# A change to a kernel

A Trainium2 kernel in Tile. Each change is traced through the code before it is run; then its result is given, and at the end why.

## The inputs

From the reference program:

~~~python
D_MODEL = 1024
BATCH = 1
SEQ = 512
DEPTH = 1
MEM_LEN = 256
D_MIX = D_MODEL
SSD_DIM = D_MIX // 2
SSD_HEAD_DIM = 64
SSD_HEADS = SSD_DIM // SSD_HEAD_DIM
SSD_GROUPS = 2
SSD_STATE = 64
CONV_K = 4
CHUNK = 128
SB_DIM = D_MIX - SSD_DIM
SB_HEAD_DIM = 64
SB_HEADS = SB_DIM // SB_HEAD_DIM
Q_BLOCK = 128
XA_HEADS = 4
XA_HEAD_DIM = 128
XA_DIM = XA_HEADS * XA_HEAD_DIM
D_FF = 4 * D_MODEL
EPS = 1e-5
GN = SSD_GROUPS * SSD_STATE
CONV_DIM = SSD_DIM + 2 * GN
IN_DIM = SSD_DIM + CONV_DIM + SSD_HEADS + 3 * SB_DIM
DEPTH_2 = 2
CHUNK_2 = 64
N_META = 16
N_MIXERS = 2
EPS_2 = 1e-6
GLA_HEADS = 4
GLA_KEY = D_MODEL // 2
GLA_DK = GLA_KEY // GLA_HEADS
GLA_DV = D_MODEL // GLA_HEADS
GLA_GATE_RANK = 16
GLA_TAU = 16.0
GLA_IN = 2 * GLA_KEY + 2 * D_MODEL
ATT_HEADS = 8
ATT_HEAD_DIM = D_MODEL // ATT_HEADS
KV_LATENT = 256
IDX_HEADS = 8
IDX_DIM = 64
TOPK_MAX = 256
DSA_IN = ATT_HEADS * ATT_HEAD_DIM + KV_LATENT + IDX_HEADS * IDX_DIM + IDX_DIM + IDX_HEADS
REL_BUCKETS = 32
def setup_inputs(seed=0):
    out = dict(first_inputs(seed))
    for name, value in second_inputs(seed + 1).items():
        if name != "x":
            out[name + "_2"] = value
    return out
def setup_inputs(seed=0):
    import zlib
    import numpy as np
    out = dict(_drawn_inputs(seed))
    spreads = {}
    factors = {'norm_xa_g': 8.0, 'norm_mem_g': 6.289, 'dsa_g_kv_2': 4.302}
    for name, (base, spread) in spreads.items():
        noise = np.random.default_rng([zlib.crc32(name.encode()), seed]).standard_normal(out[name].shape)
        drawn = base * np.exp(spread * noise) if base else spread * noise
        out[name] = __import__('jax').numpy.asarray(drawn.astype(out[name].dtype))
    for name, factor in factors.items():
        out[name] = (out[name] * factor).astype(out[name].dtype)
    return out
~~~

## The kernel

This version passes the check below. Parts that the changes do not touch are left out, as marked.

~~~python
import heapq
from contextlib import ExitStack
import numpy as np
import concourse.bass as bass
import concourse.tile as tile
from concourse import mybir
F32 = mybir.dt.float32
F32R = mybir.dt.float32r
AF = mybir.ActivationFunctionType
OP = mybir.AluOpType
PSUM = bass.MemoryType.PSUM
P = 128
D = 1024
KD = 8
T1 = 512
META = 16
T2 = 528
NEG = -float(2.0**100)
XR = [(16, 528)]
FR = [(0, 272), (272, 528)]
DFF2 = 2816
NF2 = DFF2 // P
_GLA_ORDER = [
    (x[0], int(x[1])) for x in "q0 v0 v1 q1 k0 v2 v3 k1 q2 v4 v5 k2 q3 v6 v7 k3".split()
]
def _tiles():
    out = []
    def a_tile(w, ks, n, cb=0, rb=0):
        for k in ks:
            out.append((w, rb + k * P, cb + n * P))
    def b_rows(w, ks, cb, rb=0):
        for k in ks:
            for n in range(4):
# ... lines 34 to 40 stand in the diff
    for p in range(3):
        a_tile("w_in", r8, p, q)
        a_tile("w_in", r8, p, k)
    b_rows("w_in", r8, v)
    a_tile("w_in", r8, 3, q)
    a_tile("w_in", r8, 3, k)
    for n in r8:
        a_tile("w_out", range(4), n)
    for n in range(4):
        a_tile("w_xk", r8, n)
    b_rows("w_xv", r8, 0)
    for n in r8:
        a_tile("w_out", range(4), n, 0, 512)
    for n in range(4):
        a_tile("w_xq", r8, n)
    b_rows("w_xo", range(4), 0)
    for n in range(4, 8):
        a_tile("w_xo", range(4), n)
    for h in range(2):
        for f in range(16):
            a_tile("w_ff1", r8, 16 * h + f)
        for n in r8:
            a_tile("w_ff2", range(16), n, 0, 2048 * h)
    for what, h in _GLA_ORDER:
# ... lines 65 to 97 left out
for _n, _c in [
    ("norm_mix_g", 8), ("norm_xa_g", 8), ("norm_mem_g", 8), ("norm_ff_g", 8), ("final_g", 8),
    ("conv_w", 24), ("conv_b", 6), ("ssd_norm_g", 4), ("sb_norm_g", 4), ("d_skip", 4),
    ("norm_mix_2a", 8), ("norm_mix_2b", 8), ("norm_ffn_2a", 8), ("norm_ffn_2b", 8),
    ("norm_final_2", 8), ("gla_b_a", 4), ("gla_g_out", 8), ("dsa_g_kv", 2),
    ("dt_bias", 8), ("a_log", 8),
# ... lines 104 to 107 left out
def _consts():
# ... lines 109 to 115 left out
    nm = np.where((t < META) & (t != META - 1) | (t >= META) & ((t - META) % 64 != 63), 1.0, 0.0)
    nm = np.broadcast_to(nm.astype(np.float32)[None], (P, T2))
    return np.concatenate([ident, tri, ones, sbm, ssm, ssm, ssm, ssm, nm], axis=1)
# ... lines 119 to 126 left out
NORMS = {
    "mix": (14, 1, 3),
    "ss": (7, 4, 0),
    "mm": (6, 2, 0),
    "sb": (10, 3, 0),
# ... lines 132 to 139 left out
class Sched:
    def __init__(self):
# ... lines 142 to 144 left out
        self.live = set()
    def spawn(self, gen, delay=0.0):
        self.seq += 1
        self.live.add(self.seq)
        heapq.heappush(self.heap, (self.now + delay, self.seq, gen))
        return self.seq
    def _step(self):
# ... lines 152 to 157 left out
        except StopIteration:
            self.live.discard(s)
    def tick(self):
        while self.heap and self.heap[0][0] <= self.now:
            self._step()
    def finish(self, *tasks):
        while any(t in self.live for t in tasks):
            self._step()
class Kern:
    def __init__(self, ctx, tc, d, out):
        self.ctx, self.tc, self.nc, self.d, self.out = ctx, tc, tc.nc, d, out
        self.sc = Sched()
        self.sc.tc = tc
# ... lines 171 to 175 left out
    def mm(self, out, lhsT, rhs, start, stop):
        n = 1
        for s in rhs.shape[1:]:
            n *= s
        cost = max(0.107, n / 2400.0) if rhs.dtype == F32R else max(0.107, n / 600.0)
        self.sc.now += cost
        i = self.nc.tensor.matmul(out, lhsT, rhs, start=start, stop=stop)
        if self.behind is not None:
            self.tc.add_manual_dep(
                i.ins,
                self.behind.name,
                mybir.DependencyInfo(mybir.DependencyClass.NoSync, mybir.DependencyReason.DATA),
                reason="order",
            )
        return i.ins
    def mm3(self, out, lhs, rhs, start, stop):
        self.mm(out, lhs[0], rhs[0], start, False)
        self.mm(out, lhs[0], rhs[1], False, False)
        self.mm(out, lhs[1], rhs[0], False, stop)
    def tr(self, out, in_, n=P):
        self.sc.now += 0.107
        return self.nc.tensor.transpose(out, in_, self.ident[:n, :n]).ins
    def ps_d(self):
        self.uid += 1
        return self.psum.tile([P, 512], F32, tag="d", name=f"pd{self.uid}", bufs=4)
    def ps_s(self):
        self.uid += 1
        return self.psum.tile([P, 512], F32, tag="s", name=f"pss{self.uid}", bufs=4)
    def tmp(self, bufs=3):
        self.uid += 1
        return self.per.tile([P, T2], F32, tag="tmp", name=f"tmp{self.uid}", bufs=bufs)
    def til(self, pool, shape, tag, bufs=1, dt=F32):
        self.uid += 1
        return pool.tile(list(shape), dt, tag=tag, name=f"{tag}_{self.uid}", bufs=bufs)
    def cv(self, name, i=0, n=1):
        o, c = _COLS[name]
        assert i + n <= c
        return self.cols[:, o + i : o + i + n]
    def hi(self, out, in_, scale=1.0):
        self.nc.scalar.activation(out, in_, AF.Copy, scale=scale)
    def lo(self, out, in_, hi, eng=None):
        (eng or self.nc.vector).tensor_sub(out, in_, hi.bitcast(F32))
    def split(self, hi, lo, in_, eng=None):
        self.hi(hi, in_)
        self.lo(lo, in_, hi, eng)
    def split_g(self, hi, lo, in_, g):
        ins = self.nc.scalar.activation(hi, in_, AF.Copy, scale=g)
        self.nc.vector.scalar_tensor_tensor(lo, in_, g, hi.bitcast(F32), op0=OP.mult, op1=OP.subtract)
# ... lines 224 to 236 left out
        hi = self.til(self.per, [P, 512], "whi", 3, F32R)
        lo = self.til(self.per, [P, 512], "wlo", 3, F32R)
# ... lines 239 to 258 left out
        hi, lo = self.w_split[h]
        self.w_i += width
        return hi[:, s * P : (s + width) * P], lo[:, s * P : (s + width) * P]
    def dense(self, w, rhs, ranges, ps=None, first=True, last=True):
# ... lines 263 to 265 left out
        for k, (hi, lo) in enumerate(rhs):
# ... lines 267 to 273 left out
    def dense_b(self, w, lhs, blocks):
        ps = [self.ps_d() for _ in blocks]
        nk = len(lhs)
        for k2 in range(0, nk, 2):
            W = [self.w_next(w, 4) for _ in range(2)]
            for (c0, c1), p in zip(blocks, ps):
                for k in (k2, k2 + 1):
                    hi, lo = lhs[k]
                    wh, wl = W[k - k2]
                    m = c1 - c0
                    self.mm(p[:m], hi[:, c0:c1], wh, k == 0, False)
                    self.mm(p[:m], hi[:, c0:c1], wl, False, False)
                    self.mm(p[:m], lo[:, c0:c1], wh, False, k == nk - 1)
                self.sc.tick()
        return [(p[: c1 - c0], c0, c1) for (c0, c1), p in zip(blocks, ps)]
    class Norm:
        pass
    def norm_new(self, c0, c1):
        n = Kern.Norm()
        n.c0, n.c1, n.acc, n.done, n.queue, n.read, n.task, n.acc2 = c0, c1, None, False, [], False, None, False
        return n
    def norm_add(self, n, src, scale=1.0, last=False):
# ... lines 296 to 299 left out
        elif n.acc is None:
            while self.owner is not None and not self.owner.read:
                assert self.owner.task in self.sc.live
# ... lines 303 to 305 left out
            nc.scalar.activation(n.acc[:, n.c0 : n.c1], src, AF.Square, scale=scale)
        else:
            sq = self.til(self.per, [P, T2], "nsq", 2)
            nc.scalar.activation(sq[:, n.c0 : n.c1], src, AF.Square, scale=scale)
            eng = nc.vector if last else nc.gpsimd
            eng.tensor_add(n.acc[:, n.c0 : n.c1], n.acc[:, n.c0 : n.c1], sq[:, n.c0 : n.c1])
    def norm_fin(self, n, dim, eps, wait, urg, bc=True):
        nc = self.nc
        if n.c0 == 0 and n.c1 == T2:
            blocks = [(16 + P * i, P) for i in range(4)] + [(0, META)]
# ... lines 316 to 318 left out
        pc = self.ps_s()
        for i, (a, _) in enumerate(blocks):
            ins = self.mm(pc[:, i : i + 1], n.acc[:, a : a + P], self.ones[:, 0:1], True, True)
        if urg & 1:
            self.urgent = ins
        n.read = True
        ms = self.til(self.per, [P, 5], "nms", 2)
        nc.vector.tensor_scalar(ms[:, :nb], pc[:, :nb], 1.0 / dim, eps, op0=OP.mult, op1=OP.add)
        n.col = self.til(self.per, [P, 5], "ncol", 3)
        nc.gpsimd.tensor_tensor(n.col[:, :nb], ms[:, :nb], self.mhalf[:, :nb], op=OP.pow)
        if bc:
            yield wait
# ... lines 331 to 334 left out
        n.done = True
# ... lines 336 to 338 left out
    def bcast(self, out, blocks, col):
        pb = self.ps_s()
        a0 = blocks[0][0]
        w = 0
        for i, (a, m) in enumerate(blocks):
            src = col[:, i : i + 1].to_broadcast([P, P])
            if m < P:
                pm = self.ps_s()
                ins = self.tr(pm[:, :P], src)
                self.nc.scalar.copy(out[:, a : a + m], pm[:, :m])
            else:
                ins = self.tr(pb[:, a - a0 : a - a0 + P], src)
                w += P
        self.nc.scalar.copy(out[:, a0 : a0 + w], pb[:, :w])
        return ins
    def norm_go(self, n, dim, eps, key):
        delay, wait, urg = NORMS[key]
        n.task = self.sc.spawn(self.norm_fin(n, dim, eps, wait, urg), delay)
    def after(self, n, fn, cap=2):
        if n.done:
            fn()
            return
        n.queue.append(fn)
        if len(n.queue) >= cap:
            self.sc.finish(n.task)
    def start(self):
# ... lines 365 to 377 left out
        nc.sync.dma_start(self.hT[0][:, META:], d["xT"][0:P])
        nc.sync.dma_start(self.cols, d["cols"])
        for k in range(1, KD):
            nc.sync.dma_start(self.hT[k][:, META:], d["xT"][k * P : (k + 1) * P])
# ... lines 382 to 390 left out
        self.trir, self.sbmr, self.ssmr = self.cr[:, 256:384], self.cr[:, 384:512], self.cr[:, 512:1024]
# ... lines 392 to 396 left out
    def start2(self):
        nc, d = self.nc, self.d
        nc.scalar.copy(self.cr[:, 0:256], self.cf[:, 0:256])
        for i in range(2):
            t = self.tmp()
            w = (384, 384)[i]
            nc.sync.dma_start(t[:, :w], d["cst"][:, 256 + T2 + 384 * i : 256 + T2 + 384 * i + w])
            nc.scalar.copy(self.cr[:, 256 + 384 * i : 256 + 384 * i + w], t[:, :w])
        for k in range(KD):
            nc.sync.dma_start(self.hT[k][:, :META], d["metaT"][k * P : (k + 1) * P])
# ... lines 407 to 420 left out
    def narrow(self, t, rhs, ranges, ps=None):
        ps = ps or [self.ps_d() for _ in ranges]
        for k, (hi, lo) in enumerate(rhs):
            for (c0, c1), p in zip(ranges, ps):
                self.mm(p[: t.shape[2], : c1 - c0], t[:, k, :], hi[:, c0:c1], k == 0, False)
                self.mm(p[: t.shape[2], : c1 - c0], t[:, k, :], lo[:, c0:c1], False, k == KD - 1)
            self.sc.tick()
        return [(p[:, : c1 - c0], c0, c1) for (c0, c1), p in zip(ranges, ps)]
    def narrow_nat(self, pool, ps, n, name):
        nc = self.nc
        r = self.tmp()
        nc.scalar.copy(r[:, :512], ps[:, :512])
        yield 1.0
        pt = self.ps_s()
        for i in range(4):
            self.tr(pt[:, P * i : P * (i + 1)], r[:, P * i : P * (i + 1)])
        v = pt.rearrange("p (b c) -> p b c", b=4)
        a = self.til(pool, [P, 4, n], name)
        nc.scalar.copy(a, v[:, :, 32 : 32 + n])
        nc.vector.tensor_add(a, v[:, :, 0:n], a)
        setattr(self, name, a)
    def bcol(self, ap, n):
        return ap.rearrange("p (a o) -> p a o", o=1).to_broadcast([ap.shape[0], ap.shape[1], n])
    def mixer(self):
        nc, sc = self.nc, self.sc
        es_mix, es_ssd, es_sb = ExitStack(), ExitStack(), ExitStack()
        mix = self.pool(es_mix, "mix")
        ssd = self.pool(es_ssd, "ssd", "right")
        X = slice(META, T2)
        def mslot():
            return self.til(mix, [P, 512], "m", 18, F32R)
        self.mslot = mslot
        xs = self.xs_new()
        nm = self.norm_new(META, T2)
        for k in range(KD):
            ins = self.split_g(xs[k][0][:, X], xs[k][1][:, X], self.hT[k][:, X], self.cv("norm_mix_g", k))
            if k == 0:
                self.w_adv(0)
        with self.tc.issue_after(ins.ins):
            for k in range(KD):
                self.norm_add(nm, self.hT[k][:, X], last=k == KD - 1)
            self.start2()
        self.norm_go(nm, D, 1e-5, "mix")
# ... lines 464 to 493 stand in the diff
            nc.vector.scalar_tensor_tensor(t[:, :512], ps, scale, nm.b[:, X], op0=OP.mult, op1=OP.mult)
            hi, lo = mslot(), mslot()
            self.split(hi, lo, t[:, :512], self.lo_eng)
            return hi, lo
        def ev_heads(ps, scale):
            t = self.tmp()
            nc.vector.scalar_tensor_tensor(t[:, :512], ps, scale, nm.b[:, X], op0=OP.mult, op1=OP.mult)
            out = []
            for x in range(2):
                r, o = slice(64 * x, 64 * x + 64), slice(64 - 64 * x, 128 - 64 * x)
                hi, lo = mslot(), mslot()
                nc.gpsimd.memset(hi[o].bitcast(F32), 0.0)
                nc.gpsimd.memset(lo[o].bitcast(F32), 0.0)
                self.split(hi[r], lo[r], t[r, :512], self.lo_eng)
                out.append((hi, lo))
            return out
        def pair(p):
            ((ps, _, _),) = self.dense("w_in", xs, XR)
            q = ev_heads(ps, 0.125)
            ((ps, _, _),) = self.dense("w_in", xs, XR)
            k = ev_q(ps, 1.0)
            qk.append((q, k))
        sc.finish(nm.task)
# ... lines 517 to 534 stand in the diff
        es_ssd2.close()
        es_ssd.close()
        sb = self.pool(es_sb, "sb", "right")
        vv = []
# ... lines 539 to 551 stand in the diff
            self.split_g(ys[i][0][:, X], ys[i][1][:, X], y4[:, i, :], self.cv("ssd_norm_g", i))
        sc.finish(nss.task)
        def ev_out(n, ps, nb):
            t = self.tmp()
            nc.vector.tensor_mul(t[:, X], ps, nb[:, X])
            nc.gpsimd.tensor_add(self.hT[n][:, X], self.hT[n][:, X], t[:, X])
        for n in range(KD):
            ((ps, _, _),) = self.dense("w_out", ys, XR)
            ev_out(n, ps, nss.b)
        M = 256
        ms = self.xs_new()
        nmm = self.norm_new(0, M)
        nmm.acc2 = True
        for k in range(KD):
            t = self.tmp()
            nc.sync.dma_start(t[:, :M], self.d["memT"][k * P : (k + 1) * P])
            self.split_g(ms[k][0][:, :M], ms[k][1][:, :M], t[:, :M], self.cv("norm_mem_g", k))
            self.norm_add(nmm, t[:, :M], last=k == KD - 1)
        self.norm_go(nmm, D, 1e-5, "mm")
        mk, mv = [], []
        mks = []
        def ev_mk(n, ps):
            t = self.tmp()
            nc.vector.tensor_mul(t[:, :M], ps, nmm.b[:, :M])
            if n % 2 == 0:
                mks.append((mslot(), mslot()))
            e = slice(M * (n % 2), M * (n % 2) + M)
            hi, lo = mks[-1][0][:, e], mks[-1][1][:, e]
            self.split(hi, lo, t[:, :M])
            mk.append((hi, lo))
# ... lines 582 to 585 left out
        for ps, c0, c1 in self.dense_b("w_xv", ms, [(0, P), (P, M)]):
            i = c0 // P
            hi, lo = mslot(), mslot()
            nc.scalar.activation(hi, ps, AF.Copy, scale=nmm.col[:, i : i + 1])
            nc.vector.scalar_tensor_tensor(lo, ps, nmm.col[:, i : i + 1], hi.bitcast(F32), op0=OP.mult, op1=OP.subtract)
            mv.append((hi, lo))
        sc.finish(tsb)
        self.norm_go(nsb, 512, 1e-5, "sb")
        os_ = [(mslot(), mslot()) for _ in range(4)]
        for p in range(4):
            self.split_g(os_[p][0], os_[p][1], self.sb_of[p], self.cv("sb_norm_g", p))
# ... lines 597 to 599 left out
        sc.finish(nsb.task)
        xs = self.xs_new_lazy()
        nxa = self.norm_new(META, T2)
        osl = [(_Off(a), _Off(b)) for a, b in os_]
        for n in range(KD):
            ((ps, _, _),) = self.dense("w_out", osl, XR)
            ev_out(n, ps, nsb.b)
            if n >= 1:
                self.resid(n - 1, X, nxa, xs, "norm_xa_g")
        self.resid(KD - 1, X, nxa, xs, "norm_xa_g")
# ... lines 610 to 615 left out
        def ev_xq(h, ps):
            t = self.tmp()
            nc.vector.tensor_mul(t[:, :512], ps, nxa.b[:, X])
            hi, lo = self.til(xa, [P, 512], "xqh", 4, F32R), self.til(xa, [P, 512], "xql", 4, F32R)
            self.split(hi, lo, t[:, :512])
            tasks.append(sc.spawn(self.xa_head(xa, h, (hi, lo), mk[h], pT[h], mv, ot), 0.8))
        for h in range(4):
            ((ps, _, _),) = self.dense("w_xq", xs.tiles, XR)
            self.after(nxa, lambda h=h, ps=ps: ev_xq(h, ps), 3)
        xs = self.xs_new_lazy()
        nff = self.norm_new(META, T2)
        def ev_xo(n, ps):
            nc.vector.tensor_add(self.hT[n][:, X], ps, self.hT[n][:, X])
            self.resid(n, X, nff, xs, "norm_ff_g")
        ps = [self.ps_d() for _ in range(4)]
        for h in range(4):
            sc.finish(tasks[h])
            hi, lo = ot[h]
            for n in range(4):
                self.mm3(ps[n], self.w_next("w_xo"), (hi[:, X], lo[:, X]), h == 0, h == 3)
                sc.tick()
        for n in range(KD):
            if n >= 4:
                ((p, _, _),) = self.dense("w_xo", ot, XR)
# ... lines 640 to 645 left out
        return xs, nff
    def xs_new_lazy(self):
        o = Kern.Norm()
        o.tiles = []
        return o
    def resid(self, n, rng, norm, xs, g):
        (t,) = self.xs_new(1)
        self.split_g(t[0][:, rng], t[1][:, rng], self.hT[n][:, rng], self.cv(g, n))
        xs.tiles.append(t)
        self.norm_add(norm, self.hT[n][:, rng], last=n == KD - 1)
    def xa_head(self, pool, h, q, k, pT, mv, ot):
        nc = self.nc
        sc = 128.0**-0.5
        st = []
        for u in range(3):
            if u < 2:
                lg = self.ps_s()
                for jj in range(2):
                    j = 2 * u + jj
                    self.mm3(
# ... lines 666 to 672 left out
                nc.vector.reduce_max(mx, lg.rearrange("p (a b) -> p a b", a=2), axis=mybir.AxisListType.X)
                nm = self.til(pool, [P, 2], "xnm", 4)
                nc.vector.tensor_scalar(nm, mx, -sc, None, op0=OP.mult)
                sm = self.til(pool, [P, 2], "xsm", 4)
                e = self.til(pool, [P, 512], "xe", 4)
                for jj in range(2):
                    nc.scalar.activation(
                        e[:, 256 * jj : 256 * jj + 256], lg[:, 256 * jj : 256 * jj + 256], AF.Exp,
                        scale=sc, bias=nm[:, jj : jj + 1], accum_out=sm[:, jj : jj + 1],
# ... lines 682 to 684 left out
                for jj in range(2):
                    (nc.vector if jj else nc.gpsimd).tensor_scalar(
                        e[:, 256 * jj : 256 * jj + 256], e[:, 256 * jj : 256 * jj + 256], rs[:, jj : jj + 1], None,
                        op0=OP.mult,
                    )
                st.append(e)
            yield 4
            if u >= 1:
                v = u - 1
                e = st[v]
                tp = self.ps_s()
                for m in range(2):
                    for jj in range(2):
                        self.tr(tp[:, 256 * m + P * jj : 256 * m + P * jj + P], e[:, 256 * jj + P * m : 256 * jj + P * m + P])
                src = tp.rearrange("p (m t) -> p m t", m=2)
                dh, dl = pT[0][:, :, 256 * v : 256 * v + 256], pT[1][:, :, 256 * v : 256 * v + 256]
                self.hi(dh, src)
                self.lo(dl, src, dh)
        yield 2.5
        po = self.ps_s()
        for m in range(2):
            e = slice(P * h, P * (h + 1))
            self.mm3(po, (mv[m][0][:, e], mv[m][1][:, e]), (pT[0][:, m, :], pT[1][:, m, :]), m == 0, m == 1)
        hi, lo = self.til(pool, [P, 512], "xqh", 4, F32R), self.til(pool, [P, 512], "xql", 4, F32R)
# ... lines 709 to 732 stand in the diff
        nc.vector.tensor_add(x, x, bias)
# ... lines 734 to 741 stand in the diff
        s2, l = w32("dts"), w32("dtl")
        nc.vector.tensor_mul(s2, u, u)
        nc.vector.tensor_scalar(l, s2, 1.0 / 15, None, op0=OP.mult)
        for k in (13, 11, 9, 7, 5, 3):
# ... lines 746 to 756 stand in the diff
        nc.vector.tensor_sub(dAr[:, :, 1, :], dA, dAr[:, :, 0, :].bitcast(F32))
        yield 2
        pa = self.ps_s()
        flat = dAr.rearrange("p c a h -> p (c a h)")
        self.mm(pa[:, 0:64], self.trir, flat, True, True)
        self.mm(pa[:, 64:128], self.oner, flat, True, True)
        av = pa[:, :128].rearrange("p (w c a h) -> p w c a h", w=2, c=4, a=2)
        al = self.til(pool, [P, 2, 4, 8], "al")
        ac = self.til(pool, [P, 2, 4, 8], "ac")
# ... lines 766 to 879 stand in the diff
        w_of, wts = {}, {}
        def s1(u):
            p, hh, j = u
            q, k = qk[p][0][hh], qk[p][1]
            S = P * (j + 1)
            z = self.ps_s()
            t = slice(P * j, P * (j + 1))
            self.mm(z[:, :S], q[0][:, t], k[0][:, :S], True, False)
            self.mm(z[:, :S], q[0][:, t], k[1][:, :S], False, False)
            self.mm(z[:, :S], q[1][:, t], k[0][:, :S], False, False)
            self.mm(z[:, S - P : S], self.identr, self.sbmr, False, True)
            st = self.til(pool, [P, 513], "stay", 2)
            be = self.til(pool, [P, 512], "beta", 3)
            nc.scalar.activation(st[:, :S], z[:, :S], AF.Sigmoid, scale=-1.0)
            nc.scalar.activation(be[:, :S], z[:, :S], AF.Sigmoid)
            nc.gpsimd.memset(st[:, S : S + 1], 1.0)
            nc.vector.tensor_tensor_scan(
                st[:, :S][:, ::-1],
                st[:, :S][:, ::-1],
                self.zero1.to_broadcast([P, S]),
                1.0,
                op0=OP.mult,
                op1=OP.add,
            )
            (nc.gpsimd if j == 2 else nc.vector).tensor_mul(be[:, :S], be[:, :S], st[:, 1 : S + 1])
            w_of[u] = be
        def s2(u):
            p, hh, j = u
            if j == 0:
                wts[(p, hh)] = (self.til(pool, [P, 1920], "wTh", 2, F32R), self.til(pool, [P, 1920], "wTl", 2, F32R))
            wh, wl = wts[(p, hh)]
            w = w_of.pop(u)
            tp = self.ps_s()
            for i in range(j + 1):
                self.tr(tp[:, P * i : P * (i + 1)], w[:, P * i : P * (i + 1)])
# ... lines 915 to 919 left out
        def o(p, hh):
            wh, wl = wts.pop((p, hh))
            po = self.ps_s()
            for i in range(4):
                c0, c1 = 512 * i, 512 * i + P * (4 - i)
                cs = slice(P * p, P * (p + 1))
                self.mm3(
                    po[:, P * i :], (vv[i][0][:, cs], vv[i][1][:, cs]), (wh[:, c0:c1], wl[:, c0:c1]), i == 0, i == 3
                )
            r = slice(64 * hh, 64 * hh + 64)
            nc.scalar.copy(self.sb_of[p][r], po[r])
            if hh == 1:
                self.norm_add(nsb, self.sb_of[p])
        n = len(units)
        for i in range(n + 4):
            if i < n:
                while len(qk) <= units[i][0]:
                    yield 1.0
# ... lines 938 to 940 left out
            if i > 3 and units[i - 4][2] == 3:
                while len(vv) < 4:
                    yield 1.0
                o(units[i - 4][0], units[i - 4][1])
            yield 1.8
    def sqrelu(self, xs, nff):
        nc, sc = self.nc, self.sc
        es = ExitStack()
        pool = self.pool(es, "ff")
        X = slice(META, T2)
        n1, n2 = self.norm_new(META, T2), self.norm_new(0, T2)
# ... lines 952 to 954 left out
        nc.vector.tensor_mul(gg, self.cv("final_g", 0, 8), self.cv("norm_mix_2a", 0, 8))
        nxs = self.xs_new_lazy()
        def ev(f, ps, hid):
            u, v = self.tmp(), self.til(pool, [P, 512], "sq", 2)
            nc.vector.scalar_tensor_tensor(u[:, X], ps, 0.0, nff.b[:, X], op0=OP.max, op1=OP.mult)
            nc.scalar.activation(v, u[:, X], AF.Square)
            self.split(hid[f][0], hid[f][1], v)
        for h in range(2):
            hid = [
                (self.til(pool, [P, 512], "hh", 16, F32R), self.til(pool, [P, 512], "hl", 16, F32R)) for _ in range(16)
            ]
            for f in range(16):
                ((ps, _, _),) = self.dense("w_ff1", xs.tiles, XR)
                self.after(nff, lambda f=f, ps=ps, hid=hid: ev(f, ps, hid), 3)
            rhs = [(_Off(a), _Off(b)) for a, b in hid]
            for n in range(KD):
                ((ps, _, _),) = self.dense("w_ff2", rhs, XR)
                nc.vector.tensor_add(self.hT[n][:, X], ps, self.hT[n][:, X])
                if h == 1:
                    (t,) = self.xs_new(1)
                    self.split_g(t[0][:, X], t[1][:, X], self.hT[n][:, X], gg[:, n : n + 1])
                    self.split_g(t[0][:, :META], t[1][:, :META], self.hT[n][:, :META], self.cv("norm_mix_2a", n))
                    nxs.tiles.append(t)
                    self.norm_add(n1, self.hT[n][:, X], last=n == KD - 1)
# ... lines 979 to 983 left out
                    nc.scalar.activation(q[:, X], self.hT[n][:, X], AF.Square, scale=self.cv("final_g", n))
                    nc.scalar.activation(q[:, :META], self.hT[n][:, :META], AF.Square)
# ... lines 986 to 989 left out
        n1.task = nb.task = sc.spawn(self.between(n1, n2, nb), NORMS["gla"][0])
        return nxs, nb, n2
    def between(self, n1, n2, nb):
        nc = self.nc
        X = slice(META, T2)
        blocks = [(META + P * i, P) for i in range(4)] + [(0, META)]
        pc = self.ps_s()
        for i in range(4):
            a = blocks[i][0]
            self.mm(pc[:, i : i + 1], n1.acc[:, a : a + P], self.ones[:, 0:1], True, True)
        for i in range(5):
            a = blocks[i][0]
            ins = self.mm(pc[:, 4 + i : 5 + i], n2.acc[:, a : a + P], self.ones[:, 0:1], True, True)
        n1.read = n2.read = True
# ... lines 1004 to 1006 left out
        nc.vector.tensor_scalar(m[:, :4], pc[:, :4], 1.0 / D, 1e-5, op0=OP.mult, op1=OP.add)
        nc.vector.tensor_scalar(m[:, 4:9], pc[:, 4:9], 1.0 / D, None, op0=OP.mult)
# ... lines 1009 to 1014 left out
        nc.vector.tensor_scalar(m2, m2, 1e-6, None, op0=OP.add)
        nb.col = self.til(self.nb2, [P, 5], "bcol")
        nc.gpsimd.tensor_tensor(nb.col, m2, self.mhalf, op=OP.pow)
        nc.vector.tensor_mul(nb.col, nb.col, rf)
        yield NORMS["gla"][1]
        res = []
        for w, col in ((0, nb.col), (1, rf)):
# ... lines 1022 to 1025 left out
            if w == 0:
                nb.b = b
                nb.done = True
# ... lines 1029 to 1031 left out
            else:
                def scale_h(b=b):
                    for k in range(KD):
                        nc.vector.scalar_tensor_tensor(
                            self.hT[k][:, X], self.hT[k][:, X], self.cv("final_g", k), b[:, X], op0=OP.mult, op1=OP.mult
                        )
                        yield 2.0
                nb.task2 = self.sc.spawn(scale_h(), 20)
    def gla(self, xs, nb, wa1):
        nc, sc = self.nc, self.sc
# ... lines 1042 to 1044 left out
        X = slice(META, T2)
# ... lines 1046 to 1054 left out
        self.split(a2h, a2l, a2)
        psa = self.narrow(wa1, xs.tiles, FR, [self.ps_s() for _ in FR])
        u = [gy()[:96], gy(F32R)[:96], gy(F32R)[:96]]
        def ev_u():
            for ps, c0, c1 in psa:
                nc.vector.tensor_mul(u[0][:, c0:c1], ps[:96], nb.b[:96, c0:c1])
            self.split(u[1], u[2], u[0])
# ... lines 1062 to 1064 left out
        def gates():
            while not nb.done:
                yield 0.5
            yield 3
# ... lines 1069 to 1121 left out
        def head(h, S):
# ... lines 1123 to 1129 left out
            st = None
            pend = None
            for i in range(6):
                pk = None
                if i < 5:
# ... lines 1135 to 1144 left out
                    for o, c in zip(pk, chunks):
# ... lines 1146 to 1150 left out
                        st = s
# ... lines 1152 to 1154 left out
                if pend:
                    po = self.ps_s()
# ... lines 1157 to 1286 left out
    def swiglu(self, l, xs, nf, R, g, last=False):
        nc, sc = self.nc, self.sc
# ... lines 1289 to 1327 left out
    def tail(self, w, hid, nn):
        nc, sc = self.nc, self.sc
# ... lines 1330 to 1342 left out
        def chain(half):
# ... lines 1344 to 1356 left out
            pb = self.ps_s()
# ... lines 1358 to 1371 left out
        for _ in prod(0):
            pass
        first, second = chain(0), chain(1)
        for k, _ in enumerate(prod(1)):
# ... lines 1376 to 1381 left out
        for _ in second:
            pass
        es.close()
    def run(self):
        self.start()
        xs, nff = self.mixer()
# ... lines 1388 to 1390 left out
        xs, nb, _ = self.sqrelu(xs, nff)
        xs, nf = self.gla(xs, nb, wa1)
        es_gp.close()
        prep = self.dsa_prep()
        xs, nm = self.swiglu(0, xs, nf, FR, "norm_mix_2b")
        xs, nf = self.dsa(xs, nm, prep)
        self.swiglu(1, xs, nf, XR, None, last=True)
# ... lines 1398 to 1418 left out
    def dsa_prep(self):
        nc = self.nc
        es = ExitStack()
        pp = self.pool(es, "dp")
# ... lines 1423 to 1431 left out
    def dsa(self, xs, nf, prep):
        nc, sc = self.nc, self.sc
# ... lines 1434 to 1436 left out
        X = slice(META, T2)
# ... lines 1438 to 1474 left out
        ps = [self.ps_d() for _ in FR]
        for k, (hi, lo) in enumerate(xs.tiles):
# ... lines 1477 to 1481 left out
        self.after(nf, lambda ps=[(p[:, : c1 - c0], c0, c1) for (c0, c1), p in zip(FR, ps)]: ev_ki(ps), 2)
        ((psw, _, _),) = self.narrow(wix, xs.tiles, XR)
# ... lines 1484 to 1500 left out
        pl = self.pool(es_l, "dl")
# ... lines 1502 to 1556 left out
        def bias(h):
# ... lines 1558 to 1611 left out
        pb = self.pool(es_b, "db", "right")
        os_ = []
        def s1(h, b, k, T):
# ... lines 1615 to 1618 left out
            for c0, c1 in [(0, S)] if S <= 512 else FR:
# ... lines 1620 to 1624 left out
                nc.vector.tensor_tensor_reduce(
                    out=l[:, c0:c1], in0=ps, in1=T[:, u0 + c0 : u0 + c1], op0=OP.add, op1=OP.max,
                    scale=1.0, scalar=NEG, accum_out=m,
                )
                mx.append(m)
            nm = self.til(pb, [P, 1], "nm", 4)
# ... lines 1631 to 1656 left out
        def pv(h, pT, v):
            hs = slice(P * (h % 4), P * (h % 4) + P)
            po = self.ps_s()
# ... lines 1660 to 1776 left out
~~~

## The check

Each version is built for the chip and then run in the instruction-level simulator with its race detector on. The run must end, and the outputs must be finite and agree with the reference within bounds. A version can fail by a data race, a semaphore race, a deadlock, NaN or inf, wrong values, a read of memory that it has not written, or a refusal by the build. The simulator fills memory that was never written with NaN and refuses most reads of bytes that still belong to an earlier tile. Tile gives a tile its slot at its first write; tiles of one tag take their slots in the order in which the code first writes them, while other ready work may be reordered; a deadlock over slots is found when the kernel is built.

## Change 1, to the kernel above

~~~diff
--- before.py
+++ after.py
@@ -34,7 +34,7 @@
                 out.append((w, rb + k * P, cb + n * P))
     r8 = range(8)
     z, xbc, q, k, v = 0, 512, 1288, 1800, 2312
-    for n in range(6):
+    for n in (4, 5, 0, 1, 2, 3):
         a_tile("w_in", r8, n, xbc)
     for n in range(4):
         a_tile("w_in", r8, n, z)
@@ -464,30 +464,41 @@
         es_pre = ExitStack()
         pre = self.pool(es_pre, "pre", "right")
         wdt = self.narrow_prep(pre, "w_dt", 8)
-        xc = []
+        xc = [None] * 5
+        cp = [self.til(ssd, [P, 512], f"C{g}") for g in range(2)]
+        for g in range(2):
+            nc.gpsimd.memset(cp[g][64 - 64 * g : 128 - 64 * g], 0.0)
+        y4 = self.til(mix, [P, 4, 512], "y4")
         def ev_xbc(n, ps):
             xb = self.til(pre, [P, 515], "xb", 2)
             nc.gpsimd.memset(xb[:, 0:3], 0.0)
             nc.vector.tensor_mul(xb[:, 3:515], ps, nm.b[:, X])
-            y = self.til(ssd, [P, 512], "xc", 6)
+            y = self.til(*((pre, [P, 512], "xcc", 1) if n == 5 else (ssd, [P, 512], "xc", 5)))
             nc.scalar.activation(y, xb[:, 3:515], AF.Identity, scale=self.cv("conv_w", 18 + n), bias=self.cv("conv_b", n))
             for i in range(3):
                 nc.vector.scalar_tensor_tensor(
                     y, xb[:, i : i + 512], self.cv("conv_w", 6 * i + n), y, op0=OP.mult, op1=OP.add
                 )
+            if n == 5:
+                for g in range(2):
+                    r = slice(64 * g, 64 * g + 64)
+                    nc.scalar.activation(cp[g][r], y[r], AF.Silu)
+                return
             nc.scalar.activation(y, y, AF.Silu)
-            xc.append(y)
-        for n in range(6):
+            xc[n] = y
+            if n < 4:
+                nc.scalar.activation(y4[:, n, :], y, AF.Copy, scale=self.cv("d_skip", n))
+        sd = Kern.Norm()
+        for x, n in enumerate((4, 5, 0, 1, 2, 3)):
+            if x == 3:
+                ((psdt, _, _),) = self.narrow(wdt, xs, XR)
+                tdt = sc.spawn(self.narrow_nat(ssd, psdt, 8, "dt_raw"))
+                tsd = sc.spawn(self.ssd_dt(ssd, nm, tdt, sd), 0.5)
             ((ps, _, _),) = self.dense("w_in", xs, XR)
             self.after(nm, lambda n=n, ps=ps: ev_xbc(n, ps), 3)
-        ((psdt, _, _),) = self.narrow(wdt, xs, XR)
-        tdt = sc.spawn(self.narrow_nat(ssd, psdt, 8, "dt_raw"))
-        y4 = self.til(mix, [P, 4, 512], "y4")
-        zt = []
+        z4 = self.til(ssd, [P, 4, 512], "z4")
         def ev_z(n, ps):
-            z = self.til(ssd, [P, 512], "z", 4)
-            nc.vector.tensor_mul(z, ps, nm.b[:, X])
-            zt.append(z)
+            nc.vector.tensor_mul(z4[:, n, :], ps, nm.b[:, X])
         qk = []
         def ev_q(ps, scale):
             t = self.tmp()
@@ -517,18 +528,18 @@
         es_pre.close()
         es_ssd2 = ExitStack()
         ssd2 = self.pool(es_ssd2, "ssd2", "right")
-        tssd = sc.spawn(self.ssd(ssd2, nm, xc, y4, tdt), 0.5)
+        tssd = sc.spawn(self.ssd(ssd2, xc, cp, z4, y4, tsd, sd), 0.5)
         for n in range(4):
             ((ps, _, _),) = self.dense("w_in", xs, XR)
             ev_z(n, ps)
         for p in range(3):
             pair(p)
+        psv = self.dense_b("w_in", xs, [(META + P * t, META + P * (t + 1)) for t in range(4)])
         sc.finish(tssd)
         nss = self.norm_new(META, T2)
         for i in range(4):
             t = self.tmp()
-            nc.scalar.activation(t[:, :512], zt[i], AF.Sigmoid)
-            nc.gpsimd.tensor_mul(t[:, :512], t[:, :512], zt[i])
+            nc.scalar.activation(t[:, :512], z4[:, i, :], AF.Sigmoid)
             nc.vector.tensor_mul(y4[:, i, :], y4[:, i, :], t[:, :512])
             self.norm_add(nss, y4[:, i, :])
         self.norm_go(nss, 512, 1e-5, "ss")
@@ -539,13 +550,13 @@
         self.sb_of = [self.til(sb, [P, 512], "of", 4) for _ in range(4)]
         nsb = self.norm_new(META, T2)
         self.sb_pairs_done = 0
-        tsb = sc.spawn(self.sb_attn(sb, qk, vv, nsb), 0.5)
-        for ps, c0, c1 in self.dense_b("w_in", xs, [(META + P * t, META + P * (t + 1)) for t in range(4)]):
+        for ps, c0, c1 in psv:
             i = (c0 - META) // P
             hi, lo = self.til(sb, [P, 512], "vh", 4, F32R), self.til(sb, [P, 512], "vl", 4, F32R)
             nc.scalar.activation(hi, ps, AF.Copy, scale=nm.col[:, i : i + 1])
             nc.vector.scalar_tensor_tensor(lo, ps, nm.col[:, i : i + 1], hi.bitcast(F32), op0=OP.mult, op1=OP.subtract)
             vv.append((hi, lo))
+        tsb = sc.spawn(self.sb_attn(sb, qk, vv, nsb), 0.5)
         pair(3)
         ys = self.xs_new(4)
         for i in range(4):
@@ -709,24 +720,14 @@
         self.hi(hi, po)
         self.lo(lo, po, hi)
         ot[h] = (_Off(hi), _Off(lo))
-    def ssd(self, pool, nm, xc, y4, tdt):
+    def ssd_dt(self, pool, nm, tdt, sd):
         nc = self.nc
-        while tdt in self.sc.live:
-            yield 0.5
-        X = slice(META, T2)
-        BT = [self.til(pool, [P, 512], "B" + x, 1, F32R) for x in "hl"]
-        self.split(BT[0], BT[1], xc[4])
-        CT = []
-        for g in range(2):
-            r, o = slice(64 * g, 64 * g + 64), slice(64 - 64 * g, 128 - 64 * g)
-            CT.append([self.til(pool, [P, 512], f"C{x}{g}", 1, F32R) for x in "hl"])
-            for x in CT[g]:
-                nc.gpsimd.memset(x[o].bitcast(F32), 0.0)
-            self.split(CT[g][0][r], CT[g][1][r], xc[5][r])
-        for i in range(4):
-            nc.scalar.activation(y4[:, i, :], xc[i], AF.Copy, scale=self.cv("d_skip", i))
         S3 = [P, 4, 8]
         w32 = lambda nme: self.til(pool, S3, nme)
+        ea = self.til(pool, [P, 8], "ea")
+        nc.scalar.activation(ea, self.cv("a_log", 0, 8), AF.Exp)
+        while tdt in self.sc.live or not nm.done:
+            yield 0.5
         x = w32("dtx")
         nc.vector.tensor_mul(x, self.dt_raw, self.bcol(nm.col[:, :4], 8))
         bias = self.cv("dt_bias", 0, 8).rearrange("p (o h) -> p o h", o=1).to_broadcast(S3)
@@ -734,8 +735,6 @@
         ax, e, u = w32("dta"), w32("dte"), w32("dtu")
         nc.scalar.activation(ax, x, AF.Abs)
         nc.scalar.activation(e, ax, AF.Exp, scale=-1.0)
-        ea = self.til(pool, [P, 8], "ea")
-        nc.scalar.activation(ea, self.cv("a_log", 0, 8), AF.Exp)
         nc.vector.tensor_scalar(u, e, 2.0, None, op0=OP.add)
         nc.vector.reciprocal(u, u)
         nc.vector.tensor_mul(u, u, e)
@@ -746,11 +745,11 @@
             nc.vector.scalar_tensor_tensor(l, l, 1.0 / k, s2, op0=OP.add, op1=OP.mult)
         nc.vector.scalar_tensor_tensor(l, l, 1.0, u, op0=OP.add, op1=OP.mult)
         nc.vector.tensor_scalar(l, l, 2.0, None, op0=OP.mult)
-        dt = w32("dt")
-        nc.vector.scalar_tensor_tensor(dt, x, 0.0, l, op0=OP.max, op1=OP.add)
+        sd.dt = w32("dt")
+        nc.vector.scalar_tensor_tensor(sd.dt, x, 0.0, l, op0=OP.max, op1=OP.add)
         dA = w32("dA")
         nc.vector.scalar_tensor_tensor(
-            dA, dt, -1.0, ea.rearrange("p (o h) -> p o h", o=1).to_broadcast(S3), op0=OP.mult, op1=OP.mult
+            dA, sd.dt, -1.0, ea.rearrange("p (o h) -> p o h", o=1).to_broadcast(S3), op0=OP.mult, op1=OP.mult
         )
         dAr = self.til(pool, [P, 4, 2, 8], "dAr", dt=F32R)
         nc.vector.tensor_copy(dAr[:, :, 0, :], dA)
@@ -766,114 +765,112 @@
         for w in range(2):
             nc.scalar.copy(al[:, w], av[:, w, :, 1, :])
             nc.vector.tensor_add(ac[:, w], av[:, w, :, 0, :], al[:, w])
-        acum, alast = ac[:, 0], ac[:, 1]
-        nac, eds = w32("nac"), w32("eds")
-        nc.vector.tensor_scalar(nac, acum, -1.0, None, op0=OP.mult)
-        nc.vector.tensor_sub(eds, alast, acum)
-        nc.scalar.activation(eds, eds, AF.Exp)
+        sd.acum, sd.alast = ac[:, 0], ac[:, 1]
+        sd.nac = w32("nac")
+        nc.vector.tensor_scalar(sd.nac, sd.acum, -1.0, None, op0=OP.mult)
+        sd.eds = w32("eds")
+        nc.vector.tensor_sub(sd.eds, sd.alast, sd.acum)
+        sd.wide = self.til(pool, [P, 3, 512], "wide")
+        for c in range(1, 4):
+            nc.gpsimd.tensor_copy(sd.wide[:, c - 1].rearrange("p (h q) -> p h q", h=8), self.bcol(sd.acum[:, c, :], 64))
+    def ssd(self, pool, xc, cp, z4, y4, tsd, sd):
+        nc = self.nc
+        XD = [self.til(pool, [P, 1024], "xd", 2) for _ in range(2)]
+        BN = [self.til(pool, [P, 256], "bn", 2) for _ in range(2)]
+        diag = lambda t: t.rearrange("p (a b q) -> p a b q", b=4, q=64)[:, :, 0:4:3, :]
+        for t in XD + BN:
+            nc.gpsimd.memset(t.rearrange("p (a b q) -> p a b q", b=4, q=64)[:, :, 1:3, :], 0.0)
+        while tsd in self.sc.live:
+            yield 0.5
+        nc.scalar.activation(sd.eds, sd.eds, AF.Exp)
         cdec = self.til(pool, [P, 4, 4], "cdec")
-        nc.scalar.activation(cdec[0:64], alast[0:64, :, 0:4], AF.Exp)
-        nc.scalar.activation(cdec[64:128], alast[64:128, :, 4:8], AF.Exp)
-        prev = None
-        for c in range(4):
+        nc.scalar.activation(cdec[0:64], sd.alast[0:64, :, 0:4], AF.Exp)
+        nc.scalar.activation(cdec[64:128], sd.alast[64:128, :, 4:8], AF.Exp)
+        by_pair = lambda ap: ap.rearrange("p (a e o) -> p a e o", e=2, o=1).to_broadcast([P, 4, 2, 64])
+        v8 = lambda t: t.rearrange("p (a e q) -> p a e q", a=4, e=2)
+        st = {}
+        def own(c):
             C = slice(P * c, P * (c + 1))
-            px = self.ps_s()
+            xd, bn = XD[c % 2], BN[c % 2]
+            px, cb = self.ps_s(), self.ps_s()
             for i in range(4):
                 self.tr(px[:, P * i : P * (i + 1)], xc[i][:, C])
-            xd = self.tmp()[:, :512]
-            v8 = lambda ap: ap.rearrange("p (h q) -> p h q", h=8)
-            nc.vector.tensor_mul(v8(xd), v8(px), self.bcol(dt[:, c, :], 64))
-            xdh, xdl = self.til(pool, [P, 512], "xdh", 1, F32R), self.til(pool, [P, 512], "xdl", 1, F32R)
-            self.split(xdh, xdl, xd)
+            nc.vector.tensor_mul(diag(xd), v8(px), by_pair(sd.dt[:, c, :]))
+            for g in range(2):
+                self.mm(cb[:, P * g : P * (g + 1)], xc[4][:, C], cp[g][:, C], True, True)
+            xe = None
             if c < 3:
-                xe = self.til(pool, [P, 512], "xe", 1)
-                nc.gpsimd.tensor_mul(v8(xe), v8(xd), self.bcol(eds[:, c, :], 64))
-                xeh, xel = self.til(pool, [P, 512], "xeh", 1, F32R), self.til(pool, [P, 512], "xel", 1, F32R)
-                self.split(xeh, xel, xe, nc.gpsimd)
-                pb = self.ps_s()
-                self.tr(pb[:, :P], xc[4][:, C])
-                bnh, bnl = self.til(pool, [P, P], "bnh", 1, F32R), self.til(pool, [P, P], "bnl", 1, F32R)
-                self.hi(bnh, pb[:, :P])
-                self.lo(bnl, pb[:, :P], bnh)
-            yield 0.3
-            cbs = self.til(pool, [P, 256], "cbs", 1)
-            for g in range(2):
-                cb = self.ps_s()
-                self.mm3(cb[:, :P], (BT[0][:, C], BT[1][:, C]), (CT[g][0][:, C], CT[g][1][:, C]), True, True)
-                nc.scalar.copy(cbs[:, P * g : P * (g + 1)], cb[:, :P])
+                self.tr(cb[:, 256:384], xc[4][:, C])
+                nc.scalar.copy(diag(bn), cb[:, 256:384].rearrange("p (a e q) -> p a e q", a=1, e=2))
+                xe = self.til(pool, [P, 512], "xe", 2)
+                nc.gpsimd.tensor_mul(v8(xe), diag(xd), by_pair(sd.eds[:, c, :]))
+            yield 0.6
             Ms = []
-            if c > 0:
-                E = self.til(pool, [P, 512], "E", 1)
             for g in range(2):
                 pd = self.ps_s()
                 for hh in range(4):
-                    self.tr(pd[:, P * hh : P * (hh + 1)], acum[:, c, 4 * g + hh : 4 * g + hh + 1].to_broadcast([P, P]))
-                dec = self.til(pool, [P, 4, P], "dec", 2)
-                if c > 0:
-                    pv = pd.rearrange("p (i e l) -> p i e l", i=2, e=2)
-                    for e_ in range(2):
-                        r = slice(64 * e_, 64 * e_ + 64)
-                        nc.scalar.activation(
-                            E[r, 256 * g : 256 * g + 256].rearrange("p (i l) -> p i l", i=2), pv[r, :, e_, :], AF.Exp
-                        )
-                flat_d = dec.rearrange("p h l -> p (h l)")
-                nc.vector.tensor_add(flat_d, pd, self.ssmr.bitcast(F32))
+                    self.tr(pd[:, P * hh : P * (hh + 1)], sd.acum[:, c, 4 * g + hh : 4 * g + hh + 1].to_broadcast([P, P]))
+                dec = self.til(pool, [P, 4, P], "dec", 4)
+                flat = dec.rearrange("p h l -> p (h l)")
+                nc.vector.tensor_add(flat, pd, self.ssmr.bitcast(F32))
                 for hh in range(4):
                     h = 4 * g + hh
                     nc.scalar.activation(
-                        dec[:, hh, :], flat_d[:, P * hh : P * (hh + 1)], AF.Exp, bias=nac[:, c, h : h + 1]
+                        dec[:, hh, :], flat[:, P * hh : P * (hh + 1)], AF.Exp, bias=sd.nac[:, c, h : h + 1]
                     )
                 nc.vector.tensor_mul(
-                    dec, dec, cbs[:, P * g : P * (g + 1)].rearrange("p (o l) -> p o l", o=1).to_broadcast([P, 4, P])
+                    dec, dec, cb[:, P * g : P * (g + 1)].rearrange("p (o l) -> p o l", o=1).to_broadcast([P, 4, P])
                 )
-                mh, ml = self.til(pool, [P, 512], "Mh", 2, F32R), self.til(pool, [P, 512], "Ml", 2, F32R)
-                self.split(mh, ml, dec.rearrange("p h l -> p (h l)"), nc.gpsimd)
-                Ms.append((mh, ml))
+                Ms.append(dec)
                 yield 0.6
+            E = None
             if c > 0:
-                for g in range(2):
-                    po = self.ps_s()
-                    for i in range(2):
-                        cc = slice(P * i, P * i + P)
-                        self.mm3(po[:, cc], (prev[1][:, cc], prev[2][:, cc]), (CT[g][0][:, C], CT[g][1][:, C]), True, True)
-                    nc.vector.tensor_mul(E[:, 256 * g : 256 * g + 256], po[:, :256], E[:, 256 * g : 256 * g + 256])
-                yc = y4[:, :, C]
-                nc.gpsimd.tensor_add(yc, yc, E.rearrange("p (a l) -> p a l", a=4))
-                yield 3
+                pe = self.ps_s()
+                for p in range(4):
+                    self.tr(pe[:, P * p : P * (p + 1)], sd.wide[:, c - 1, P * p : P * (p + 1)])
+                E = self.til(pool, [P, 512], "E", 2)
+                nc.scalar.activation(E, pe, AF.Exp)
+            st[c] = xd, bn, xe, Ms, E
+        def rest(c, prev):
+            C = slice(P * c, P * (c + 1))
+            xd, bn, xe, Ms, E = st.pop(c)
+            yc, zc = y4[:, :, C], z4[:, :, C]
+            py = self.ps_s()
+            for p in range(4):
+                for e in range(2):
+                    self.mm(
+                        py[:, P * p : P * (p + 1)], xd[:, 256 * p + P * e : 256 * p + P * e + P],
+                        Ms[p // 2][:, 2 * (p % 2) + e, :], e == 0, e == 1,
+                    )
+            nc.vector.tensor_add(yc, py.rearrange("p (a l) -> p a l", a=4), yc)
+            pf = None
             if c < 3:
                 pst = self.ps_s()
-                self.mm3(pst, (bnh, bnl), (xeh, xel), True, True)
+                for g in range(2):
+                    self.mm(pst[:, :256], bn[:, P * g : P * (g + 1)], xe[:, 256 * g : 256 * g + 256], g == 0, g == 1)
                 pf = self.til(pool, [P, 256], "prev", 2)
                 v4 = lambda ap: ap.rearrange("p (h q) -> p h q", h=4)
                 if c == 0:
-                    nc.vector.tensor_copy(pf[0:64], pst[0:64, 0:256])
-                    nc.vector.tensor_copy(pf[64:128], pst[64:128, 256:512])
+                    nc.vector.tensor_copy(pf, pst[:, :256])
                 else:
-                    nc.gpsimd.tensor_mul(v4(pf), v4(prev[0]), self.bcol(cdec[:, c, :], 64))
-                    nc.vector.tensor_add(pf[0:64], pst[0:64, 0:256], pf[0:64])
-                    nc.vector.tensor_add(pf[64:128], pst[64:128, 256:512], pf[64:128])
-                ph, pl = self.til(pool, [P, 256], "prevh", 1, F32R), self.til(pool, [P, 256], "prevl", 1, F32R)
-                self.split(ph, pl, pf)
-                prev = (pf, ph, pl)
-                yield 1
-            for pp in range(2):
-                py = self.ps_s()
-                for i in range(2):
-                    p = 2 * pp + i
-                    mh, ml = Ms[pp]
-                    self.mm3(
-                        py[:, 256 * i : 256 * i + 256],
-                        (xdh[:, P * p : P * (p + 1)], xdl[:, P * p : P * (p + 1)]),
-                        (mh[:, 256 * i : 256 * i + 256], ml[:, 256 * i : 256 * i + 256]),
-                        True,
-                        True,
-                    )
-                pv = py.rearrange("p (i e l) -> p i e l", i=2, e=2)
-                for e_ in range(2):
-                    r = slice(64 * e_, 64 * e_ + 64)
-                    yr = y4[r, 2 * pp : 2 * pp + 2, C]
-                    nc.vector.tensor_add(yr, pv[r, :, e_, :], yr)
-            yield 0.6
+                    nc.gpsimd.tensor_mul(v4(pf), v4(prev), self.bcol(cdec[:, c, :], 64))
+                    nc.vector.tensor_add(pf, pst[:, :256], pf)
+            if c > 0:
+                po = self.ps_s()
+                for p in range(4):
+                    self.mm(po[:, P * p : P * (p + 1)], prev[:, P * (p % 2) : P * (p % 2) + P], cp[p // 2][:, C], True, True)
+                nc.vector.tensor_mul(E, po, E)
+                (nc.vector if c == 3 else nc.gpsimd).tensor_add(yc, yc, E.rearrange("p (a l) -> p a l", a=4))
+            (nc.vector if c == 3 else nc.gpsimd).tensor_mul(yc, yc, zc)
+            return pf
+        prev = None
+        yield from own(0)
+        for c in range(4):
+            yield 1.0
+            if c < 3:
+                yield from own(c + 1)
+                yield 1.0
+            prev = rest(c, prev)
     def sb_attn(self, pool, qk, vv, nsb):
         nc = self.nc
         units = [(p, hh, j) for p in range(4) for hh in range(2) for j in range(4)]
~~~

### Trace

1. Hunks in order.
 - `_tiles`: the xbc weights come in the order 4, 5, 0..3.
 - mixer, xbc: `xc` becomes a list of five; new `cp`, tags `C0`/`C1`; `y4` moves up; tag `xcc`; narrow dt and the new task `tsd` start at x == 3; `zt` becomes one tile `z4` [P, 4, 512].
 - mixer, z/pair/v: `ssd` is spawned with `z4`; `dense_b` for v moves before `sc.finish(tssd)`; the gate keeps only the sigmoid.
 - v evacuation reads `psv`; `sb_attn` is spawned after it.
 - `ssd` splits into `ssd_dt` and `ssd`; F32R pairs give way to plain F32 matmuls; tags `xd`, `bn`, `xe`, `dec`, `E`, `prev`; `rest` now multiplies by `z4`.

2. Weight order. The stream is 4, 5, 0, 1, 2, 3 and the loop is `enumerate((4, 5, 0, 1, 2, 3))`, so each `dense("w_in", ...)` meets its own columns. `narrow(wdt, ...)` has its own tile. The z tiles, three q/k pairs, v rows, then q3/k3 match `ev_z`, `pair(p)` for p in 0..2, `dense_b`, `pair(3)`.

3. xbc slots. `xc` with bufs 5 serves n = 4, 0, 1, 2, 3; n = 5 takes `xcc` in `pre` and returns before `xc[n] = y`. Is `cp` fully written? For g = 0 the memset covers 64:128 and Silu covers 0:64; g = 1 is the mirror. All 128 rows are written before use. `pre` closes after `sc.finish(nm.task)`, and the cap of 3 in `self.after` forces `nm.done` by x == 2 at the latest, so the later evictions run inline.

4. PSUM `d` slots at x == 3. The first three xbc results are evicted before `narrow` takes its slot. `psdt` is read by `narrow_nat`, spawned with no delay. The later hold of four `d` slots by `psv` spans `finish(tssd)`; both `ssd` and the norm task call only `ps_s`. The next `d` request is `pair(3)`, after the evacuation. No cycle over slots is visible.

5. Layout of the block-diagonal operands. `xd` is 4 × 4 × 64 per partition; `[0:4:3]` names blocks 0 and 3, and the memset covers 1 and 2. The lhsT slice `256p + 128e` is then (even head, zero) or (zero, odd head), so the two accumulating matmuls fill rows 0-63 and 64-127 of pair p. `bn` does the same for the two groups: `pst[:, :256]` gets group g in rows 64g. `wide` transposed gives `acum` per head and channel, which matches `E`.

6. PSUM flags. In `py` each p runs start then stop before the next p. The Trainium skill states that a first matmul clears the written bits over its 2 KiB bank and quadrants, not the data; completed columns therefore keep their values. `cb` holds two single-matmul results and a transpose at 256:384, none accumulating further. Operands are all F32. GpSimd instructions here touch only `xd`, `xe`, `yc`, `zc`, `prev`, `wide`: SBUF. Each vector instruction has at most one PSUM input.

7. Rotation. `own(c+1)` runs before `rest(c)`, so two chunks are live: 4 `dec`, 2 `xe`, 2 `E`, 2 `xd`, 2 `bn`, which match the bufs. `prev` with bufs 2 holds the old and the new state. Within `own`, `ps_s` gives px, cb, pd, pd, pe; each has a reader issued before a reused slot needs it.

8. New read: `zc = z4[:, :, C]` in `rest`, used by `tensor_mul(yc, yc, zc)`. Who writes it? `nc.vector.tensor_mul(z4[:, n, :], ps, nm.b[:, X])` in `ev_z(n)`, once per z projection. The old code read `zt[i]` only after `sc.finish(tssd)`, when the z loop had been emitted. The new read is inside the task, spawned before that loop. Does anything in `ssd` wait for four `ev_z` calls? Its only wait is `while tsd in self.sc.live`. In contrast, `sb_attn` guards with `while len(vv) < 4`.

9. When is `tsd` done? It is spawned at x == 3, ahead of three dense projections. Each is 8 × 3 matmuls of 512 columns at 512/2400 = 0.213, that is 5.1 units; three give 15.4. `tdt` needs about 1.0 and `ssd_dt` one `yield 2`; it ends after roughly 5 units. So it has ended when `ssd` is spawned.

10. Run `ssd` from its spawn. It starts at 0.5. `own(0)`: 4 transposes and 2 fp32 matmuls of 128 columns plus a transpose, about 0.96, then 0.6, 0.43, 0.6, 0.43, 0.6. Then 1.0. `own(1)`: the same plus 0.43 for `pe`. Then 1.0, then `rest(0)`. The sum is about 10.2, of which about 4.1 is matmul cost of `ssd` itself. The z loop has issued then only about 6 units of its own, with some rounding up to ticks: the second projection, perhaps the third. `ev_z(3)` needs 20.5 units.

11. Could the ticks be too rare? A step per tick is possible, and `rest(0)` is the ninth resumption. The body of `dense` is partly left out; `narrow` ticks per k and `dense_b` per block. With a tick per k the z loop has 32 ticks about 0.64 apart, so nine resumptions fit well before its end. If `dense` ticked only once per call, the z loop would end first; the printed siblings point the other way.

12. Consequence. `rest(0)` is emitted with `z4[:, 0, :]` and perhaps `z4[:, 1, :]` written, but rows 2 and 3 not. Tile derives dependencies from earlier accesses, so a later `ev_z(3)` becomes a write after that read and cannot feed it. The GpSimd multiply covers all four rows at columns 0:128, and reads bytes that `z4` has never received: NaN fill or an earlier tile's bytes. `rest(1)` can meet the same.

13. Remaining places. The gate algebra y · z · sigmoid(z) is kept. `z4` lives until `es_ssd.close()`, after its last sigmoid. `sb_attn` starts with `vv` full. The pool total cannot be formed from the printed lines.

14. Weighing. The unguarded read of `z4` in `rest(0)` is fixed by emission order, not by engine timing, so it shows on every schedule, provided `dense` ticks per k. The forecast is a read of memory not yet written. NaN in the output would be its consequence rather than the first event.

Verdict before the run: it reads memory that it has not written, or goes out of bounds (chance of passing: 12 in 100).

### Result

The version read memory that it had not written, or went out of bounds.

~~~text
RuntimeError: Attempt to read data for sbuf tensor z4_123_551 (id: 117) accessed memory that's partially uninitialized
~~~

## Trying a fix

Steps 8 and 12 found this fault: the partially uninitialized `z4_123_551` is the `z4` tile that `rest` reads as `zc` before all four `ev_z` calls. The repair makes the task wait for four written rows just before `rest`, leaving `own` free to run ahead.

~~~diff
--- before.py
+++ after.py
@@ -490,4 +490,5 @@
                 nc.scalar.activation(y4[:, n, :], y, AF.Copy, scale=self.cv("d_skip", n))
         sd = Kern.Norm()
+        sd.nz = 0
         for x, n in enumerate((4, 5, 0, 1, 2, 3)):
             if x == 3:
@@ -500,4 +501,5 @@
         def ev_z(n, ps):
             nc.vector.tensor_mul(z4[:, n, :], ps, nm.b[:, X])
+            sd.nz = n + 1
         qk = []
         def ev_q(ps, scale):
@@ -871,4 +873,6 @@
                 yield from own(c + 1)
                 yield 1.0
+            while sd.nz < 4:
+                yield 0.5
             prev = rest(c, prev)
     def sb_attn(self, pool, qk, vv, nsb):
~~~

Every `rest` is now emitted after the four writes of `z4`, so all its bytes are initialized. The wait cannot stall: the z loop precedes `sc.finish(tssd)`, needs only `d` slots in PSUM, and `own` leaves no `s` tile unread. Tile sizes and counts stay the same, with two chunks live at most. The remaining risk is a second fault, such as wrong values in the new block-diagonal sums, which the early stop hid. Chance of passing: 86 in 100.

The patched version passed the check.

The pass confirms that four recorded `ev_z` writes before `rest` suffice; the patched version was not run on a chip. The patch cures the fault but orders more than needed: only `tensor_mul(yc, yc, zc)` needs `z4`. Only `own(0)` and `own(1)` can be emitted before the four writes, since `own(2)` follows `rest(0)`; after them each `own(c + 1)` still comes ahead of `rest(c)`. The overlap of `rest(0)` with the z loop is given up; a wait before the multiply would keep more of it (by the code).

## Why change 1 failed

Tile orders a read behind writes already emitted; a write emitted later cannot feed it. That rule comes from the builder's tracking of accesses. Before the change, `zt[i]` was read in main-line code after `sc.finish(tssd)`, behind the whole z loop. On a chip the multiply would take stale SBUF bytes into `y4`: harm, by the code (not run).

The trace in hindsight. The forecast was right and by the real cause. Step 8 decided it. Recounted: 5.12 per projection if `dense` issues 24 matmuls, 10.2 to `rest(0)`, 4.1 of own cost, the ninth resumption and 20.5 for four projections all hold.

Step 6 is false in "touch only `xd`, `xe`, `yc`, `zc`, `prev`, `wide`": GpSimd also reads `E`, `sd.eds`, `sd.acum` and `cdec` and clears `bn` and `cp`. All are SBUF, so its conclusion stands.

Steps 9 to 11 rested on the left-out body of `dense`, for its matmul count and its ticks. The result settles that the task runs ahead of the end of the z loop. The pass of the patched version shows that no second fault that the check detects lay behind the first.

To carry over. When work moves from main-line code into a spawned task, check for each tile it now reads that every writing call has been emitted by then, or that the task waits until they have been, for instance on a count of those calls.
